# A change to a kernel

A Trainium2 kernel in raw Bass. Each change is traced through the code before it is run; then its result is given, and at the end why.

## The inputs

From the reference program:

~~~python
D_MODEL = 1024
BATCH = 1
SEQ = 512
DEPTH = 2
GRID_W = 64
CTX_LEN = 256
N_MIXERS = 2
N_RET = (DEPTH + 1) // 2
N_MLA = DEPTH // 2
EPS = 1e-6
ROPE_BASE = 10000.0
RET_HEADS = 4
RET_DK = D_MODEL // RET_HEADS
RET_DV = 2 * RET_DK
RET_VW = RET_HEADS * RET_DV
RET_CHUNK = 128
RET_IN = 2 * D_MODEL + 3 * RET_VW
MLA_HEADS = 8
MLA_NOPE = 128
MLA_ROPE = 64
MLA_QK = MLA_NOPE + MLA_ROPE
MLA_V = 128
MLA_Q_RANK = 384
MLA_KV_RANK = 256
MLA_IN = MLA_Q_RANK + MLA_KV_RANK + MLA_ROPE
ATTN_BLOCK = 128
N_EXPERTS = 64
TOP_K = 8
N_GROUPS = 8
TOPK_GROUPS = 4
EXPERT_FF = 256
SHARED_FF = 256
ROUTED_SCALE = 2.5
kernel_name = 'hybrid_retention_mla_moe_dit'
~~~

The reference program's inputs, by name, type and shape:

~~~text
x: float32 [1, 512, 1024]
c: float32 [1, 1024]
ctx: float32 [1, 256, 1024]
c_ctx: float32 [1024]
ada_w: float32 [2, 1024, 6144]
ada_b: float32 [2, 6144]
norm_mix: float32 [2, 1024]
norm_ffn: float32 [2, 1024]
ret_w_in: float32 [1, 1024, 8192]
ret_decay_f: float32 [1, 4]
ret_decay_b: float32 [1, 4]
ret_w_o: float32 [1, 2048, 1024]
mla_w_in: float32 [1, 1024, 704]
mla_q_a_norm: float32 [1, 384]
mla_w_q_b: float32 [1, 384, 1536]
mla_kv_a_norm: float32 [1, 256]
mla_w_kv_b: float32 [1, 256, 2048]
mla_q_norm: float32 [1, 192]
mla_k_norm: float32 [1, 192]
mla_w_o: float32 [1, 1024, 1024]
router_w: float32 [2, 1024, 64]
router_bias: float32 [2, 64]
exp_w_gu: float32 [2, 64, 1024, 512]
exp_w_down: float32 [2, 64, 256, 1024]
sh_w_gu: float32 [2, 1024, 512]
sh_w_down: float32 [2, 256, 1024]
~~~

## The kernel

This version passes the check below. Parts that the changes do not touch are left out, as marked.

~~~python
from contextlib import ExitStack
import numpy as np
import concourse.bass as bass
from concourse import mybir
ALU = mybir.AluOpType
ACT = mybir.ActivationFunctionType
AX_X = mybir.AxisListType.X
F32 = mybir.dt.float32
F32R = mybir.dt.float32r
BF16 = mybir.dt.bfloat16
U32 = mybir.dt.uint32
I32 = mybir.dt.int32
P = 128
D = 1024
KD = D // P
SEQ, CTX = 512, 256
TC, TL = CTX // P, SEQ // P
T = TC + TL
GRID_W = 64
EPS = 1e-6
H, DK, DV = 4, 256, 512
VW = H * DV
MH, NOPE, ROPE, MV = 8, 128, 64, 128
# ... lines 24 to 27 left out
FF = 256
ROUTED_SCALE = 2.5
NC = 512
# ... lines 31 to 34 left out
class Kit:
# ... lines 36 to 39 left out
    def sem(self, name):
        self.n += 1
        self.sems.append(self.nc.alloc_semaphore(f"{name}_{self.n}"))
        return self.sems[-1]
# ... lines 44 to 47 left out
    def sb(self, ctx, name, shape, dt=F32):
        self.n += 1
        return ctx.enter_context(self.nc.sbuf_tensor(f"{name}_{self.n}", shape, dt))
# ... lines 51 to 56 stand in the diff
    W = 6 * D
    RING = 4
    groups = W // NC // RING
    with ExitStack() as ctx:
        cond = k.sb(ctx, "cond", [P, 2, KD])
        silu = k.sb(ctx, "silu", [P, KD, 2])
        ring = k.sb(ctx, "ring", [P, RING, KD, NC])
        bias = k.sb(ctx, "bias", [2, depth * W])
        rows = k.sb(ctx, "rows", [2, depth * W])
        acc = k.ps(ctx, "acc", [P, RING, NC])
        cond_in, bias_in, silu_ready = k.sem("cond_in"), k.sem("bias_in"), k.sem("silu_ready")
        w_in = [k.sem(f"ada_w_in{j}") for j in range(RING)]
        slot_free, bank_free = k.sem("slot_free"), k.sem("bank_free")
        product, rows_ready, rows_out = k.sem("product"), k.sem("rows_ready"), k.sem("rows_out")
        block = ctx.enter_context(nc.Block())
# ... lines 72 to 87 left out
        def _(act):
            act.wait_ge(cond_in, 32)
            act.activation(silu[:].rearrange("p k s -> p s k"), cond[:], ACT.Silu).then_inc(silu_ready, 1)
        @block.tensor
        def _(pe):
            pe.wait_ge(silu_ready, 1)
            with pe.Fori(0, depth * groups) as g:
                for j in range(RING):
                    pe.wait_ge(w_in[j], 16 * (g + 1))
                    pe.wait_ge(bank_free, RING * g + j + 1)
                    for kk in range(KD):
                        mm = pe.matmul(acc[0:2, j, :], silu[:, kk, :], ring[:, j, kk, :],
                                       start=(kk == 0), stop=(kk == KD - 1))
                        if kk == KD - 1:
                            mm.then_inc(product, 1)
        @block.vector
        def _(dve):
            dve.sem_inc(bank_free, RING)
            dve.wait_ge(bias_in, 16)
            with dve.Fori(0, depth * groups) as g:
                for j in range(RING):
                    dve.wait_ge(product, RING * g + j + 1)
                    at = bass.ds((g * RING + j) * NC, NC)
                    dve.tensor_tensor(rows[:, at], acc[0:2, j, :], bias[:, at], ALU.add).then_inc(rows_ready, 1)
# ... lines 112 to 118 stand in the diff
    streams = sorted({int(t >= TC) for t in tiles})
    with ExitStack() as ctx:
        gain = k.sb(ctx, "gain", [P, D])
        scale = k.sb(ctx, "scale", [P, 2, D])
# ... lines 123 to 128 left out
        h = k.sb(ctx, "h", [P, 2, D])
        turned = k.ps(ctx, "turned", [P, 2, D])
# ... lines 131 to 137 stand in the diff
        def _(sp):
            if x_dram is not None:
                sp.dma_start(x_sb[:, 0:TC], x_dram[0].rearrange("b (t p) d -> p (b t) d", p=P)).then_inc(x_in, 16)
                sp.dma_start(x_sb[:, TC:T], x_dram[1].rearrange("b (t p) d -> p (b t) d", p=P)).then_inc(x_in, 16)
            sp.dma_start(gain[:], norm_w.partition_broadcast(P)).then_inc(rows_in, 16)
# ... lines 143 to 153 left out
        def _(act):
            if x_dram is not None:
                act.wait_ge(x_in, 32)
            for i, t in enumerate(tiles):
                if i:
                    act.wait_ge(squares, i)
                act.activation(square[:], x_sb[:, t], ACT.Square, accum_out=ms[:, t:t + 1]).then_inc(squares, 1)
            act.wait_ge(ms_ready, 1)
            act.activation(root[:, t0:T], mse[:, t0:T], ACT.Sqrt).then_inc(root_ready, 1)
            for i, t in enumerate(tiles):
                act.wait_ge(h_turned, i + 1)
                act.activation(hT[:, :, i * P:(i + 1) * P], turned[:, i % 2].rearrange("p (k m) -> p k m", k=KD),
# ... lines 166 to 171 stand in the diff
            dve.wait_ge(squares, n)
            dve.tensor_scalar(mse[:, t0:T], ms[:, t0:T], 1.0 / D, EPS, ALU.mult, ALU.add).then_inc(ms_ready, 1)
# ... lines 174 to 176 left out
            dve.wait_ge(scale_ready, len(streams))
            for i, t in enumerate(tiles):
                s = int(t >= TC)
                if i >= 2:
                    dve.wait_ge(h_turned, i - 1)
                    if h_dram is not None:
                        dve.wait_ge(h_out[i % 2], 16 * (i // 2))
# ... lines 184 to 195 stand in the diff
def reached(s, i):
# ... lines 197 to 207 stand in the diff
        tri = k.sb(ctx, "tri", [P, 2, P])
        dec = k.sb(ctx, "dec", [P, 2, H])
# ... lines 210 to 217 stand in the diff
        gate = x_sb[:].rearrange("p t (s n) -> p s t n", s=2)
# ... lines 219 to 227 left out
        qk_ps = [bank[:, 0], bank[:, 1]]
        vg_ps = [bank[:, 2], bank[:, 3]]
        turn_ps = [bank[:, 4], bank[:, 5]]
# ... lines 231 to 237 stand in the diff
        lg_step, tri_done, table_ready = k.sem("lg_step"), k.sem("tri_done"), k.sem("table_ready")
        scored, probs_ready = k.sem("scored"), k.sem("probs_ready")
# ... lines 240 to 248 stand in the diff
                sp.dma_start(cos[:], c["ret_cos"].rearrange("p (t a b n) -> p t a b n", t=TL, a=2, b=2)).then_inc(const_in, 16)
                sp.dma_start(sin[:], c["ret_sin"].rearrange("p (t a b n) -> p t a b n", t=TL, a=2, b=2)).then_inc(const_in, 16)
                sp.dma_start(rel[:], c["ret_rel"].rearrange("p (s n) -> p s n", s=2)).then_inc(const_in, 16)
                sp.dma_start(tri[:], c["ret_tri"].rearrange("p (s n) -> p s n", s=2)).then_inc(const_in, 16)
# ... lines 253 to 283 stand in the diff
                    pe.wait_ge(probs_ready, T * h + i - 1 + 1)
                js = range(TC) if i < TC else range(T)
# ... lines 286 to 299 left out
            def turn_o(h, i):
                pe.wait_ge(o_ready, T * h + i + 1 + 1)
                if i >= 2:
                    pe.wait_ge(oT_ready, T * h + i - 1 + 1)
                for j in range(4):
                    mm = pe.transpose(turn_ps[i % 2][:, j * P:(j + 1) * P], o[:, i % 2, j * P:(j + 1) * P], ident[:])
# ... lines 306 to 332 stand in the diff
                        scores(h, i + 1)
# ... lines 334 to 337 left out
        @block.scalar
# ... lines 339 to 371 stand in the diff
                        act.wait_ge(y_done, n + 1)
                        act.wait_ge(squares, n + 1)
                        act.activation(square[:], y_ps[s], ACT.Square, accum_out=ss[:, s:s + 1]).then_inc(squares, 1)
# ... lines 375 to 419 stand in the diff
                    if i >= 2:
# ... lines 421 to 438 left out
                for i in range(T):
# ... lines 440 to 454 left out
                    else:
# ... lines 456 to 480 stand in the diff
                sp.dma_start(x_sb[:, 0:TC], x_dram[0].rearrange("b (t p) d -> p (b t) d", p=P)).then_inc(x_in, 16)
                sp.dma_start(x_sb[:, TC:T], x_dram[1].rearrange("b (t p) d -> p (b t) d", p=P)).then_inc(x_in, 16)
# ... lines 483 to 512 stand in the diff
# ... lines 513 to 515 left out
    GU = 3
    streams = sorted({int(t >= TC) for t in tiles})
    with ExitStack() as ctx:
        w_gu = k.sb(ctx, "sh_gu", [P, KD, 2 * FF])
        w_down = k.sb(ctx, "sh_down", [P, K2, D])
        gate = k.sb(ctx, "gate", [P, 2, D])
# ... lines 522 to 524 left out
        gated = k.sb(ctx, "gated", [P, 2, D])
# ... lines 526 to 528 left out
        before = k.sb(ctx, "before", [P, P], BF16)
# ... lines 530 to 565 left out
        gu_ps = [bank[:, 2 + g] for g in range(GU)]
        turn_ps = bank[:, 5, 0:FF]
        y_ps = bank[:, 6:8].rearrange("p b n -> p (b n)")
        gu_in, down_in, gate_in = k.sem("gu_in"), k.sem("down_in"), k.sem("gate_in")
        gu_done, silu_ready, prod_ready, prod_turned, prodT_ready, y_done, gated_ready, x_ready = (
            k.sem(x) for x in ("gu_done", "silu_ready", "prod_ready", "prod_turned", "prodT_ready", "y_done", "gated_ready", "x_ready"))
# ... lines 572 to 575 left out
        block = ctx.enter_context(nc.Block())
        @block.sync
        def _(sp):
            sp.dma_start(rw[:], a["router_w"][layer].rearrange("(k p) e -> p k e", p=P)).then_inc(const_in, 16)
            sp.dma_start(bias[:], a["router_bias"][layer].partition_broadcast(P)).then_inc(const_in, 16)
            sp.dma_start(lower[:], c["lower"].rearrange("p (g f) -> p g f", g=NG)).then_inc(const_in, 16)
            sp.wait_ge(made, 1)
            sp.dma_start(book.table_dram.rearrange("(p b) o -> p (b o)", p=P), nowhere[:]).then_inc(table_zeroed, 16)
            sp.dma_start(w_gu[:], a["sh_w_gu"][layer].rearrange("(k p) n -> p k n", p=P)).then_inc(gu_in, 16)
            sp.dma_start(w_down[:], a["sh_w_down"][layer].rearrange("(k p) n -> p k n", p=P)).then_inc(down_in, 16)
            for s in streams:
                sp.dma_start(gate[:, s], mod_dram[s, layer][5 * D:6 * D].partition_broadcast(P)).then_inc(gate_in, 16)
            sp.wait_ge(expert_ready, 1)
            sp.dma_start(book.expert_dram, expert_i[:]).then_inc(expert_out, 16)
            sp.wait_ge(expert_out, 16)
# ... lines 591 to 753 left out
def experts(k, ident, layer, book, h_dram, y_dram):
    nc, a = k.nc, k.a
    K2 = FF // P
    HK = KD // 2
    with ExitStack() as ctx:
        raw_gu = k.sb(ctx, "raw_gu", [P, 2, HK, 2 * FF])
        raw_down = k.sb(ctx, "raw_down", [P, K2, D])
        gu_hi = k.sb(ctx, "gu_hi", [P, 2, KD, 2 * FF], F32R)
        gu_lo = k.sb(ctx, "gu_lo", [P, 2, KD, 2 * FF], F32R)
        down_hi = k.sb(ctx, "down_hi", [P, 2, K2, D], F32R)
        down_lo = k.sb(ctx, "down_lo", [P, 2, K2, D], F32R)
# ... lines 765 to 770 left out
        xT_hi = k.sb(ctx, "xT_hi", [P, 2, D], F32R)
        xT_lo = k.sb(ctx, "xT_lo", [P, 2, D], F32R)
        act_g = k.sb(ctx, "act_g", [P, FF])
        prod = k.sb(ctx, "prod", [P, FF])
        prodT_hi = k.sb(ctx, "prodT_hi", [P, FF], F32R)
        prodT_lo = k.sb(ctx, "prodT_lo", [P, FF], F32R)
        y = k.sb(ctx, "y", [P, 2, D])
        bank = k.ps(ctx, "bank", [P, 8, NC])
        turn_ps = bank[:, 0:2].rearrange("p b n -> p (b n)")
        gu_ps = [bank[:, 2], bank[:, 3]]
        small_ps = bank[:, 4, 0:FF]
        y_ps = bank[:, 6:8].rearrange("p b n -> p (b n)")
# ... lines 783 to 792 left out
        turned, xT_hi_ready, xT_ready, gu_done, silu_ready, prod_ready = (
            k.sem(x) for x in ("turned", "xT_hi_ready", "xT_ready", "gu_done", "silu_ready", "prod_ready"))
        prod_turned, prodT_hi_ready, prodT_ready, y_done, y_ready = (
            k.sem(x) for x in ("prod_turned", "prodT_hi_ready", "prodT_ready", "y_done", "y_ready"))
        block = ctx.enter_context(nc.Block())
# ... lines 798 to 827 left out
        def _(pool):
# ... lines 829 to 868 left out
            pool.sem_inc(passed, 1)
# ... lines 870 to 879 stand in the diff
                    pe.wait_ge(xT_ready, 2 * i + j)
                for kk in range(KD):
                    mm = pe.transpose(turn_ps[:, kk * P:(kk + 1) * P], rows[:, j, kk * P:(kk + 1) * P], ident[:])
                mm.then_inc(turned, 1)
            def gate_up(i, j):
# ... lines 885 to 887 left out
                for kk in range(KD):
# ... lines 889 to 895 stand in the diff
                for kk in range(K2):
                    mm = pe.transpose(small_ps[:, kk * P:(kk + 1) * P], prod[:, kk * P:(kk + 1) * P], ident[:])
                mm.then_inc(prod_turned, 1)
            def down(i, j):
# ... lines 900 to 903 left out
                for half in range(2):
# ... lines 905 to 911 stand in the diff
            for way in range(2):
                mm = pe.transpose(small_ps[:, way * book.blocks:(way + 1) * book.blocks], table_f[:, way],
                                  ident[0:book.blocks, 0:book.blocks])
# ... lines 915 to 1023 left out
def combine(k, layer, x_sb, tiles, book, y_dram, mod_dram):
# ... lines 1025 to 1027 left out
    RING = 4
    streams = sorted({int(t >= TC) for t in tiles})
    with ExitStack() as ctx:
        gate = k.sb(ctx, "gate", [P, 2, D])
        picked = k.sb(ctx, "picked", [P, RING, HALF, D])
        acc = k.sb(ctx, "acc", [P, D])
        gate_in, added = k.sem("gate_in"), k.sem("added")
        picked_in = [k.sem(f"picked_in{r}") for r in range(RING)]
        block = ctx.enter_context(nc.Block())
# ... lines 1037 to 1039 left out
        def _(sp):
            for s in streams:
                sp.dma_start(gate[:, s], mod_dram[s, layer][5 * D:6 * D].partition_broadcast(P)).then_inc(gate_in, 16)
            for t in range(n):
                for s in range(2):
                    m = 2 * t + s
                    if m >= RING:
                        sp.wait_ge(added, STEPS * ((m - RING) // 2) + HALF * (s + 1))
                    sp.dma_start(picked[:, m % RING], y_rows[t, s]).then_inc(picked_in[m % RING], 16)
# ... lines 1049 to 1073 left out
        self.slot = k.sb(ctx, "slot", [P, n, TOPK], U32)
# ... lines 1075 to 1083 left out
        h_dram = nc.dram_tensor(f"h_{layer}", [n * P, D], F32).ap()
        with ExitStack() as normed:
            hT = k.sb(normed, "hT", [P, KD, n * P])
# ... lines 1087 to 1099 left out
        w = k.sb(ctx, "w_in", [P, KD, MLA_IN])
# ... lines 1101 to 1103 left out
        cos = k.sb(ctx, "cos", [P, TL, 2, 2, ROPE // 4])
        sin = k.sb(ctx, "sin", [P, TL, 2, 2, ROPE // 4])
# ... lines 1106 to 1113 left out
        turn_ps = [bank[:, 4:6].rearrange("p b n -> p (b n)"), bank[:, 6:8].rearrange("p b n -> p (b n)")]
        w_in, rows_in = k.sem("w_in"), k.sem("rows_in")
        product, copied, squared = k.sem("product"), k.sem("copied"), k.sem("squared")
# ... lines 1117 to 1124 left out
        block = ctx.enter_context(nc.Block())
        @block.sync
        def _(sp):
            for half in range(2):
                ks = slice(half * KD // 2, (half + 1) * KD // 2)
                sp.dma_start(w[:, ks], a["mla_w_in"][0].rearrange("(k p) n -> p k n", p=P)[:, ks]).then_inc(w_in, 16)
            sp.dma_start(gq[:], a["mla_q_a_norm"][0].partition_broadcast(P)).then_inc(rows_in, 16)
            sp.dma_start(gkv[:], a["mla_kv_a_norm"][0].partition_broadcast(P)).then_inc(rows_in, 16)
            sp.dma_start(gkr[:], a["mla_k_norm"][0, NOPE:QK].partition_broadcast(P)).then_inc(rows_in, 16)
            sp.dma_start(cos[:], c["mla_cos"].rearrange("p (t a b n) -> p t a b n", t=TL, a=2, b=2)).then_inc(rows_in, 16)
            sp.dma_start(sin[:], c["mla_sin"].rearrange("p (t a b n) -> p t a b n", t=TL, a=2, b=2)).then_inc(rows_in, 16)
# ... lines 1136 to 1205 left out
def latent_up(k, qaT, kvaT, q_sb, kv_sb, rq, rk):
    nc, a = k.nc, k.a
    KQ, KK = QR // P, KVR // P
# ... lines 1209 to 1216 left out
        product, copied, squared, reduced = k.sem("product"), k.sem("copied"), k.sem("squared"), k.sem("reduced")
        mean_ready, root_ready, step = k.sem("mean_ready"), k.sem("root_ready"), k.sem("step")
        items = [("q", t) for t in range(TL)] + [("kv", t) for t in range(T)]
        block = ctx.enter_context(nc.Block())
        @block.sync
        def _(sp):
            sp.dma_start(wq[:], a["mla_w_q_b"][0].rearrange("(k p) n -> p k n", p=P)).then_inc(wq_in, 16)
            sp.dma_start(wkv[:], a["mla_w_kv_b"][0].rearrange("(k p) n -> p k n", p=P)).then_inc(wkv_in, 16)
# ... lines 1225 to 1287 left out
        cos = k.sb(ctx, "cos", [P, TL, 2, 2, ROPE // 4])
        sin = k.sb(ctx, "sin", [P, TL, 2, 2, ROPE // 4])
# ... lines 1290 to 1309 left out
        top_step, inv_step, attended, oT_ready = k.sem("top_step"), k.sem("inv_step"), k.sem("attended"), k.sem("oT_ready")
        block = ctx.enter_context(nc.Block())
# ... lines 1312 to 1317 left out
        def _(sp):
            sp.dma_start(gqn[:], a["mla_q_norm"][0, 0:NOPE].partition_broadcast(P)).then_inc(rows_in, 16)
            sp.dma_start(gqr[:], a["mla_q_norm"][0, NOPE:QK].partition_broadcast(P)).then_inc(rows_in, 16)
            sp.dma_start(gkn[:], a["mla_k_norm"][0, 0:NOPE].partition_broadcast(P)).then_inc(rows_in, 16)
            sp.dma_start(cos[:], c["mla_cos"].rearrange("p (t a b n) -> p t a b n", t=TL, a=2, b=2)).then_inc(rows_in, 16)
            sp.dma_start(sin[:], c["mla_sin"].rearrange("p (t a b n) -> p t a b n", t=TL, a=2, b=2)).then_inc(rows_in, 16)
# ... lines 1324 to 1338 left out
                    def head(x, lo, hi):
                        return x[:, :, bass.ds(h, 1), lo:hi].rearrange("p t o n -> p t (o n)")
# ... lines 1341 to 1513 left out
def latent_attention(k, ident, x_sb, mod_dram):
    with ExitStack() as ctx:
        oT = k.sb(ctx, "oT", [P, MH, SEQ])
        with ExitStack() as heads:
# ... lines 1518 to 1521 left out
            with ExitStack() as low:
                qaT = k.sb(low, "qaT", [P, QR // P, SEQ])
                kvaT = k.sb(low, "kvaT", [P, KVR // P, T * P])
                with ExitStack() as h:
                    hT = k.sb(h, "hT", [P, KD, T * P])
                    norm_modulate(k, ident, 1, 0, k.a["norm_mix"][1], mod_dram, list(range(T)), x_sb=x_sb, hT=hT)
# ... lines 1528 to 1534 stand in the diff
# ... lines 1535 to 1540 left out
    def rope(rot_dim):
        ang = np.stack(angles(rot_dim), 1).astype(np.float32)
        cos = np.repeat(np.cos(ang)[:, :, None, :], 2, axis=2)
        sin = np.sin(ang)[:, :, None, :] * np.array([-1, 1], np.float32)[None, None, :, None]
# ... lines 1545 to 1557 left out
def build(nc, a, consts, out, dbg=None):
    k = Kit(nc, a, consts)
    mod_dram = nc.dram_tensor("mod", [2, 2, 6 * D], F32).ap()
    y_dram = nc.dram_tensor("y", [T * TOPK * P, D], F32).ap()
    with ExitStack() as ctx:
        ident = k.sb(ctx, "ident", [P, P])
        ident_in = k.sem("ident_in")
        with nc.Block() as block:
            @block.sync
            def _(sp):
                sp.dma_start(ident[:], consts["ident"]).then_inc(ident_in, 16)
# ... lines 1569 to 1581 stand in the diff
        expert_layer(k, ident, 1, x_sb, list(range(TC, T)), mod_dram, y_dram)
        x_out = k.sem("x_out")
        with nc.Block() as block:
            @block.sync
            def _(sp):
                sp.dma_start(out[0].rearrange("(t p) d -> p t d", p=P), x_sb[:, TC:T]).then_inc(x_out, 16)
                sp.wait_ge(x_out, 16)
# ... lines 1589 to 1609 left out
~~~

## The check

Each version is built for the chip and then run in the instruction-level simulator with its race detector on. The run must end, and the outputs must be finite and agree with the reference within bounds. A version can fail by a data race, a semaphore race, a deadlock, NaN or inf, wrong values, a read of memory that it has not written, or a refusal by the build. The simulator fills memory that was never written with NaN and refuses most reads of bytes that still belong to an earlier tile.

## Change 1, to the kernel above

~~~diff
--- before.py
+++ after.py
@@ -51,6 +51,10 @@
     def ps(self, ctx, name, shape, dt=F32):
         self.n += 1
         return ctx.enter_context(self.nc.psum_tensor(f"{name}_{self.n}", shape, dt))
+def three_passes(pe, out, hi, lo, w_hi, w_lo, first, final):
+    pe.matmul(out, hi, w_hi, start=first, stop=False)
+    pe.matmul(out, hi, w_lo, start=False, stop=False)
+    return pe.matmul(out, lo, w_hi, start=False, stop=final)
 def conditioning(k, mod_dram):
     nc, a = k.nc, k.a
     depth = a["ada_w"].shape[0]
@@ -112,7 +116,7 @@
                     dve.wait_ge(rows_ready, RING * g + j + 1)
                     dve.sem_inc(bank_free, 1)
                     dve.sem_inc(slot_free, 1)
-def norm_modulate(k, ident, layer, which, norm_w, mod_dram, tiles, x_sb, hT, x_dram=None, h_dram=None):
+def norm_modulate(k, ident, layer, which, norm_w, mod_dram, tiles, x_sb, hT, hT_lo=None, x_dram=None, h_dram=None):
     nc, a = k.nc, k.a
     n = len(tiles)
     t0 = tiles[0]
@@ -131,7 +135,7 @@
         x_in, rows_in = k.sem("x_in"), k.sem("rows_in")
         squares, ms_ready, root_ready, rinv_ready = k.sem("squares"), k.sem("ms_ready"), k.sem("root_ready"), k.sem("rinv_ready")
         scale_ready, scaled, h_ready = k.sem("scale_ready"), k.sem("scaled"), k.sem("h_ready")
-        h_turned, hT_ready = k.sem("h_turned"), k.sem("hT_ready")
+        h_turned, hT_ready, lo_ready = k.sem("h_turned"), k.sem("hT_ready"), k.sem("lo_ready")
         h_out = [k.sem("h_out0"), k.sem("h_out1")]
         block = ctx.enter_context(nc.Block())
         @block.sync
@@ -166,6 +170,11 @@
                                ACT.Copy).then_inc(hT_ready, 1)
         @block.vector
         def _(dve):
+            def split(i):
+                dve.wait_ge(hT_ready, i + 1)
+                at = slice(i * P, (i + 1) * P)
+                dve.tensor_tensor(hT_lo[:, :, at], turned[:, i % 2].rearrange("p (k m) -> p k m", k=KD), hT[:, :, at].bitcast(F32),
+                                  ALU.subtract).then_inc(lo_ready, 1)
             dve.wait_ge(rows_in, 16 * (1 + 2 * len(streams)))
             for s in streams:
                 dve.scalar_tensor_tensor(scale[:, s], scale[:, s], 1.0, gain[:], ALU.add, ALU.mult).then_inc(scale_ready, 1)
@@ -184,12 +193,16 @@
                 dve.scalar_tensor_tensor(h[:, i % 2], x_sb[:, t], rinv[:, t:t + 1], scale[:, s], ALU.mult, ALU.mult).then_inc(scaled, 1)
                 dve.wait_ge(scaled, i + 1)
                 dve.tensor_tensor(h[:, i % 2], h[:, i % 2], shift[:, s], ALU.add).then_inc(h_ready, 1)
+                if hT_lo is not None and i:
+                    split(i - 1)
+            if hT_lo is not None:
+                split(n - 1)
         @block.tensor
         def _(pe):
             for i in range(n):
                 pe.wait_ge(h_ready, i + 1)
                 if i >= 2:
-                    pe.wait_ge(hT_ready, i - 1)
+                    pe.wait_ge(hT_ready if hT_lo is None else lo_ready, i - 1)
                 for kk in range(KD):
                     mm = pe.transpose(turned[:, i % 2, kk * P:(kk + 1) * P], h[:, i % 2, kk * P:(kk + 1) * P], ident[:])
                 mm.then_inc(h_turned, 1)
@@ -197,11 +210,14 @@
     if s == 0:
         return list(range(i + 1))
     return list(range(i, TC)) if i < TC else list(range(TC)) + list(range(i, T))
-def retention(k, ident, hT, oT, x_sb):
+def retention(k, ident, hT, hT_lo, oT_dram, x_sb):
     nc, a, c = k.nc, k.a, k.c
     w_in = a["ret_w_in"][0].rearrange("(k p) n -> p k n", p=P)
     with ExitStack() as ctx:
-        ring = k.sb(ctx, "w", [P, 2, KD, NC])
+        raw = k.sb(ctx, "w", [P, 2, KD, DK])
+        w_hi = k.sb(ctx, "w_hi", [P, 2, KD, DK], F32R)
+        w_lo = k.sb(ctx, "w_lo", [P, 2, KD, DK], F32R)
+        oT = k.sb(ctx, "oT", [P, 4, T * P])
         cos = k.sb(ctx, "cos", [P, TL, 2, 2, 64])
         sin = k.sb(ctx, "sin", [P, TL, 2, 2, 64])
         rel = k.sb(ctx, "rel", [P, 2, T * P])
@@ -210,8 +226,8 @@
         lgp = k.sb(ctx, "lgp", [P, 2, H])
         lg = k.sb(ctx, "lg", [P, 2, H])
         decay = k.sb(ctx, "decay", [P, 2, T * P])
-        qk = k.sb(ctx, "qk", [P, 2, NC])
-        rot = k.sb(ctx, "rot", [P, 2, 2, 2, 64])
+        qk = k.sb(ctx, "qk", [P, 2, DK])
+        rot = k.sb(ctx, "rot", [P, 2, 2, 64])
         qT = k.sb(ctx, "qT", [P, 2, T * P])
         kT = k.sb(ctx, "kT", [P, 2, T * P])
         v = k.sb(ctx, "v", [P, T, DV])
@@ -231,7 +247,8 @@
         score_ps = [bank[:, 0:2].rearrange("p b n -> p (b n)"), bank[:, 2:4].rearrange("p b n -> p (b n)")]
         y_ps = [bank[:, 6], bank[:, 7]]
         const_in, dec_in = k.sem("const_in"), k.sem("dec_in")
-        w_qk, w_v, w_gf, w_gb = (k.sem(x) for x in ("w_qk", "w_v", "w_gf", "w_gb"))
+        w_in_raw = [k.sem("w_in0"), k.sem("w_in1")]
+        w_hi_ready, w_ready, oT_out = k.sem("w_hi_ready"), k.sem("w_ready"), k.sem("oT_out")
         weighed = k.sem("weighed")
         qk_done, qk_read, vg_done, vg_read = k.sem("qk_done"), k.sem("qk_read"), k.sem("vg_done"), k.sem("vg_read")
         rope_step, qk_ready, qk_turned, qkT_ready = k.sem("rope_step"), k.sem("qk_ready"), k.sem("qk_turned"), k.sem("qkT_ready")
@@ -240,9 +257,11 @@
         y_done, squares, ms_ready, root_ready, rinv_ready = (k.sem(x) for x in ("y_done", "squares", "ms_ready", "root_ready", "rinv_ready"))
         read_ready, o_ready, o_turned, oT_ready = k.sem("read_ready"), k.sem("o_ready"), k.sem("o_turned"), k.sem("oT_ready")
         block = ctx.enter_context(nc.Block())
-        VG = 3 * T
-        wv = w_in[:, :, 2 * D:].rearrange("p k (s h n) -> p s h k n", s=3, h=H)
-        wqk = w_in[:, :, 0:2 * D].rearrange("p k (s h n) -> p s h k n", s=2, h=H)
+        PIECES = 8
+        QU = 2 * T
+        VG = 6 * T
+        w_qk = w_in[:, :, 0:2 * D].rearrange("p k (s h n) -> p s h k n", s=2, h=H)
+        w_vg = w_in[:, :, 2 * D:].rearrange("p k (s h f n) -> p s f h k n", s=3, h=H, f=2)
         @block.sync
         def _(sp):
             with nc.allow_non_contiguous_dma(reason="small constants"):
@@ -253,31 +272,29 @@
                 sp.dma_start(dec[:, 0], a["ret_decay_f"][0].partition_broadcast(P)).then_inc(dec_in, 16)
                 sp.dma_start(dec[:, 1], a["ret_decay_b"][0].partition_broadcast(P)).then_inc(dec_in, 16)
                 with sp.Fori(0, H) as h:
-                    sp.wait_ge(vg_done, VG * h + 1)
-                    for s in range(2):
-                        sp.dma_start(ring[:, 0, :, s * DK:(s + 1) * DK], wqk[:, s, h]).then_inc(w_qk, 16)
-                    sp.dma_start(ring[:, 1], wv[:, 0, h]).then_inc(w_v, 16)
-                    sp.wait_ge(qk_done, T * (h + 1))
-                    sp.dma_start(ring[:, 0], wv[:, 1, h]).then_inc(w_gf, 16)
-                    sp.wait_ge(vg_done, VG * h + T + 1)
-                    sp.dma_start(ring[:, 1], wv[:, 2, h]).then_inc(w_gb, 16)
+                    for piece in range(PIECES):
+                        sp.wait_ge(w_ready, PIECES * h + piece + 1)
+                        w = w_qk[:, piece, h] if piece < 2 else w_vg[:, piece // 2 - 1, piece % 2, h]
+                        sp.dma_start(raw[:, piece % 2], w).then_inc(w_in_raw[piece % 2], 16)
+            sp.wait_ge(oT_out, 16 * (H + 1))
         @block.tensor
         def _(pe):
             for opened in (vg_done, qk_turned, o_turned):
                 pe.sem_inc(opened, 1)
             def project(out, slot, t):
                 for kk in range(KD):
-                    mm = pe.matmul(out, hT[:, kk, t * P:(t + 1) * P], ring[:, slot, kk, :],
-                                   start=(kk == 0), stop=(kk == KD - 1))
+                    at = slice(t * P, (t + 1) * P)
+                    mm = three_passes(pe, out, hT[:, kk, at], hT_lo[:, kk, at], w_hi[:, slot, kk], w_lo[:, slot, kk],
+                                      kk == 0, kk == KD - 1)
                 return mm
-            def turn_qk(h, t):
-                pe.wait_ge(qk_ready, T * h + t + 1)
-                if t >= 2:
-                    pe.wait_ge(qkT_ready, 2 * (T * h + t - 1))
+            def turn_qk(h, u):
+                pe.wait_ge(qk_ready, QU * h + u + 1)
+                if u >= 2:
+                    pe.wait_ge(qkT_ready, QU * h + u - 1)
                 else:
                     pe.wait_ge(oT_ready, T * h + 1)
-                for j in range(4):
-                    mm = pe.transpose(turn_ps[t % 2][:, j * P:(j + 1) * P], qk[:, t % 2, j * P:(j + 1) * P], ident[:])
+                for j in range(2):
+                    mm = pe.transpose(turn_ps[u % 2][:, j * P:(j + 1) * P], qk[:, u % 2, j * P:(j + 1) * P], ident[:])
                 mm.then_inc(qk_turned, 1)
             def scores(h, i):
                 if i >= 2:
@@ -306,27 +323,26 @@
                 mm.then_inc(o_turned, 1)
             with pe.Fori(0, H) as h:
                 pe.wait_ge(probs_ready, T * h + 1)
-                for ci, (w_sem, w_count) in enumerate(((w_qk, 2), (w_v, 1), (w_gf, 1), (w_gb, 1))):
-                    pe.wait_ge(w_sem, 16 * w_count * (h + 1))
+                for piece in range(PIECES):
+                    pe.wait_ge(w_ready, PIECES * h + piece + 1 + 2)
                     for t in range(T):
-                        if ci == 0:
-                            if t >= 2:
-                                pe.wait_ge(qk_read, T * h + t - 1)
-                            mm = project(qk_ps[t % 2], 0, t)
-                            mm.then_inc(qk_done, 1)
-                            if t >= 1:
-                                turn_qk(h, t - 1)
+                        if piece < 2:
+                            u = piece * T + t
+                            if u >= 2:
+                                pe.wait_ge(qk_read, QU * h + u - 1)
+                            project(qk_ps[u % 2][:, 0:DK], piece % 2, t).then_inc(qk_done, 1)
+                            if u >= 1:
+                                turn_qk(h, u - 1)
                         else:
-                            m = (ci - 1) * T + t
+                            m = (piece - 2) * T + t
                             if m >= 2:
                                 pe.wait_ge(vg_read, VG * h + m - 1)
-                            mm = project(vg_ps[m % 2], ci % 2, t)
-                            mm.then_inc(vg_done, 1)
+                            project(vg_ps[m % 2][:, 0:DK], piece % 2, t).then_inc(vg_done, 1)
                             if m == 0:
-                                turn_qk(h, T - 1)
-                pe.wait_ge(qkT_ready, 2 * T * (h + 1))
+                                turn_qk(h, QU - 1)
+                pe.wait_ge(qkT_ready, QU * (h + 1))
                 pe.wait_ge(vg_read, VG * (h + 1))
-                pe.wait_ge(qk_read, T * (h + 1))
+                pe.wait_ge(qk_read, QU * (h + 1))
                 scores(h, 0)
                 for i in range(T):
                     if i + 1 < T:
@@ -339,33 +355,44 @@
         def _(act):
             for opened in (squares, oT_ready):
                 act.sem_inc(opened, 1)
+            act.sem_inc(oT_out, 16)
             act.wait_ge(dec_in, 32)
             act.activation(lgp[:], dec[:], ACT.Exp).then_inc(lg_step, 1)
             act.wait_ge(const_in, 64)
             act.wait_ge(lg_step, 2)
-            with act.Fori(0, H) as h:
+            def split(n, slot):
+                act.wait_ge(w_in_raw[slot], 8 * (n + 2 - slot))
+                act.activation(w_hi[:, slot], raw[:, slot], ACT.Copy).then_inc(w_hi_ready, 1)
+            def head(h, more):
                 act.wait_ge(probs_ready, T * h + 1)
                 for s in range(2):
                     act.activation(decay[:, s], rel[:, s], ACT.Exp, scale=lg[:, s, bass.ds(h, 1)]).then_inc(table_ready, 1)
-                for t in range(T):
-                    act.wait_ge(qk_turned, T * h + t + 1 + 1)
-                    at = slice(t * P, (t + 1) * P)
-                    turned = turn_ps[t % 2].rearrange("p (s d n) -> p s d n", s=2, d=2)
-                    act.activation(qT[:, :, at], turned[:, 0], ACT.Copy).then_inc(qkT_ready, 1)
-                    act.activation(kT[:, :, at], turned[:, 1], ACT.Copy, scale=DK ** -0.5).then_inc(qkT_ready, 1)
-                for m in range(VG):
-                    t = m % T
-                    act.wait_ge(vg_done, VG * h + m + 1 + 1)
-                    if m < T:
-                        if m == 0:
-                            act.wait_ge(o_ready, T * h + 1)
-                        act.activation(v[:, t], vg_ps[m % 2], ACT.Copy).then_inc(vg_read, 1)
-                    else:
-                        act.activation(gate[:, m // T - 1, t], vg_ps[m % 2], ACT.Silu).then_inc(vg_read, 1)
-                def copy_oT(h, i):
+                for piece in range(PIECES):
+                    for t in range(T):
+                        if piece < 2:
+                            u = piece * T + t
+                            act.wait_ge(qk_turned, QU * h + u + 1 + 1)
+                            dst, scale = (qT, 1.0) if piece == 0 else (kT, DK ** -0.5)
+                            act.activation(dst[:, :, t * P:(t + 1) * P], turn_ps[u % 2][:, 0:DK].rearrange("p (d n) -> p d n", d=2),
+                                           ACT.Copy, scale=scale).then_inc(qkT_ready, 1)
+                            continue
+                        m = (piece - 2) * T + t
+                        act.wait_ge(vg_done, VG * h + m + 1 + 1)
+                        half = slice(piece % 2 * DK, (piece % 2 + 1) * DK)
+                        if piece < 4:
+                            if m == 0:
+                                act.wait_ge(o_ready, T * h + 1)
+                            act.activation(v[:, t, half], vg_ps[m % 2][:, 0:DK], ACT.Copy).then_inc(vg_read, 1)
+                        else:
+                            act.activation(gate[:, piece // 2 - 2, t, half], vg_ps[m % 2][:, 0:DK], ACT.Silu).then_inc(vg_read, 1)
+                    if piece + 2 < PIECES or more:
+                        split(PIECES * h + piece + 2, piece % 2)
+                def copy_oT(i):
                     act.wait_ge(o_turned, T * h + i + 1 + 1)
-                    act.activation(oT[:, bass.ds(h * 4, 4), i * P:(i + 1) * P],
-                                   turn_ps[i % 2].rearrange("p (d n) -> p d n", d=4), ACT.Copy).then_inc(oT_ready, 1)
+                    if i == 0:
+                        act.wait_ge(oT_out, 16 * (h + 1))
+                    act.activation(oT[:, :, i * P:(i + 1) * P], turn_ps[i % 2].rearrange("p (d n) -> p d n", d=4),
+                                   ACT.Copy).then_inc(oT_ready, 1)
                 for i in range(T):
                     for s in range(2):
                         n = 2 * (T * h + i) + s
@@ -375,45 +402,59 @@
                         act.wait_ge(ms_ready, n + 1)
                         act.activation(root[:, s:s + 1], mse[:, s:s + 1], ACT.Sqrt).then_inc(root_ready, 1)
                     if i >= 1:
-                        copy_oT(h, i - 1)
-                copy_oT(h, T - 1)
+                        copy_oT(i - 1)
+                copy_oT(T - 1)
+                act.wait_ge(oT_ready, T * (h + 1) + 1)
+                act.dma_start(oT_dram[bass.ds(h, 1)].rearrange("o p d n -> p (o d) n"), oT[:]).then_inc(oT_out, 16)
+            split(0, 0)
+            split(1, 1)
+            with act.Fori(0, H - 1) as h:
+                head(h, more=True)
+            head(H - 1, more=False)
         @block.vector
         def _(dve):
+            def split(slot, n):
+                dve.wait_ge(w_hi_ready, n + 1)
+                dve.tensor_tensor(w_lo[:, slot], raw[:, slot], w_hi[:, slot].bitcast(F32), ALU.subtract).then_inc(w_ready, 1)
             for opened in (probs_ready, read_ready, o_ready):
                 dve.sem_inc(opened, 1)
+            dve.sem_inc(w_ready, 2)
             dve.wait_ge(const_in, 64)
             dve.wait_ge(lg_step, 1)
             dve.tensor_scalar(lg[:], lgp[:], -1.0, None, ALU.mult).then_inc(lg_step, 1)
-            with dve.Fori(0, H) as h:
+            def head(h, more):
                 for s in range(2):
                     dve.wait_ge(table_ready, 2 * h + s + 1)
                     at = slice((T - 1) * P, T * P) if s == 0 else slice(0, P)
                     dve.tensor_tensor(decay[:, s, at], decay[:, s, at], tri[:, s], ALU.mult).then_inc(tri_done, 1)
-                for t in range(T):
-                    n = T * h + t
-                    dve.wait_ge(qk_done, n + 1)
-                    if t >= 2:
-                        dve.wait_ge(qk_turned, n - 1 + 1)
-                    else:
-                        dve.wait_ge(qk_turned, T * h + 1)
-                    if t < TC:
-                        dve.tensor_copy(qk[:, t % 2], qk_ps[t % 2]).then_inc(qk_ready, 1)
+                for piece in range(PIECES):
+                    for t in range(T if piece < 2 else 0):
+                        u = piece * T + t
+                        n = QU * h + u
+                        dve.wait_ge(qk_done, n + 1)
+                        if u >= 2:
+                            dve.wait_ge(qk_turned, n - 1 + 1)
+                        else:
+                            dve.wait_ge(qk_turned, QU * h + 1)
+                        if t < TC:
+                            dve.tensor_copy(qk[:, u % 2], qk_ps[u % 2][:, 0:DK]).then_inc(qk_ready, 1)
+                            dve.wait_ge(qk_ready, n + 1)
+                            dve.sem_inc(qk_read, 1)
+                            continue
+                        m = 2 * TL * h + TL * piece + t - TC
+                        src = qk_ps[u % 2][:, 0:DK].rearrange("p (a b n) -> p a b n", a=2, b=2)
+                        dst = qk[:, u % 2].rearrange("p (a b n) -> p a b n", a=2, b=2)
+                        lt = t - TC
+                        dve.tensor_tensor(dst, src, cos[:, lt], ALU.mult).then_inc(rope_step, 1)
+                        for b in range(2):
+                            dve.tensor_tensor(rot[:, :, b], src[:, :, 1 - b], sin[:, lt, :, b], ALU.mult).then_inc(rope_step, 1)
+                        dve.wait_ge(rope_step, 3 * (m + 1))
+                        dve.sem_inc(qk_read, 1)
+                        dve.tensor_tensor(qk[:, u % 2], qk[:, u % 2], rot[:].rearrange("p a b n -> p (a b n)"),
+                                          ALU.add).then_inc(qk_ready, 1)
                         dve.wait_ge(qk_ready, n + 1)
-                        dve.sem_inc(qk_read, 1)
-                        continue
-                    m = TL * h + t - TC
-                    src = qk_ps[t % 2].rearrange("p (s a b n) -> p s a b n", s=2, a=2, b=2)
-                    dst = qk[:, t % 2].rearrange("p (s a b n) -> p s a b n", s=2, a=2, b=2)
-                    lt = t - TC
-                    for s in range(2):
-                        dve.tensor_tensor(dst[:, s], src[:, s], cos[:, lt], ALU.mult).then_inc(rope_step, 1)
-                        for b in range(2):
-                            dve.tensor_tensor(rot[:, s, :, b], src[:, s, :, 1 - b], sin[:, lt, :, b], ALU.mult).then_inc(rope_step, 1)
-                    dve.wait_ge(rope_step, 6 * (m + 1))
-                    dve.sem_inc(qk_read, 1)
-                    dve.tensor_tensor(qk[:, t % 2], qk[:, t % 2], rot[:].rearrange("p s a b n -> p (s a b n)"),
-                                      ALU.add).then_inc(qk_ready, 1)
-                    dve.wait_ge(qk_ready, n + 1)
+                    if piece + 2 < PIECES or more:
+                        split(piece % 2, PIECES * h + piece + 2)
                 def weigh(h, i):
                     n = T * h + i
                     dve.wait_ge(scored, n + 1)
@@ -456,25 +497,44 @@
                         dve.wait_ge(o_turned, T * h + 1)
                     dve.tensor_tensor(o[:, i % 2], read[:, 0], read[:, 1], ALU.add).then_inc(o_ready, 1)
                     dve.wait_ge(o_ready, n + 1 + 1)
-def project_out(k, oT, kt, w, gate_row, mod_dram, x_sb, tiles, x_dram=None):
+            split(0, 0)
+            split(1, 1)
+            with dve.Fori(0, H - 1) as h:
+                head(h, more=True)
+            head(H - 1, more=False)
+def project_out(k, kt, w, gate_row, mod_dram, x_sb, tiles, oT=None, oT_dram=None, x_dram=None):
     nc = k.nc
     n = len(tiles)
+    KP = 4
+    pieces = kt // KP
     streams = sorted({int(t >= TC) for t in tiles})
     with ExitStack() as ctx:
-        w_sb = k.sb(ctx, "wo", [P, 2, kt, NC])
+        raw_w = k.sb(ctx, "raw_wo", [P, KP, NC])
+        raw_o = k.sb(ctx, "raw_oT", [P, KP, n * P]) if oT is None else None
+        w_hi, w_lo = k.sb(ctx, "wo_hi", [P, 2, KP, NC], F32R), k.sb(ctx, "wo_lo", [P, 2, KP, NC], F32R)
+        o_hi, o_lo = k.sb(ctx, "oT_hi", [P, kt, n * P], F32R), k.sb(ctx, "oT_lo", [P, kt, n * P], F32R)
         gate = k.sb(ctx, "gate", [P, 2, D])
         gated = k.sb(ctx, "gated", [P, 2, NC])
-        acc = k.ps(ctx, "acc", [P, 4, NC])
-        w_in = [k.sem("wo_in0"), k.sem("wo_in1")]
+        acc = k.ps(ctx, "acc", [P, 8, NC])
+        w_in, o_in = k.sem("wo_in"), k.sem("oT_in")
+        w_hi_ready, w_ready, o_hi_ready, o_split = (k.sem(x) for x in ("w_hi_ready", "w_ready", "o_hi_ready", "o_split"))
         x_in, gate_in = k.sem("x_in"), k.sem("gate_in")
-        product, gated_ready, x_ready = k.sem("product"), k.sem("gated_ready"), k.sem("x_ready")
+        product, w_used, gated_ready, x_ready = k.sem("product"), k.sem("w_used"), k.sem("gated_ready"), k.sem("x_ready")
         block = ctx.enter_context(nc.Block())
+        def o_piece(q):
+            return raw_o[:] if oT is None else oT[:, q * KP:(q + 1) * KP]
         @block.sync
         def _(sp):
             for j in range(2):
-                for part in range(2):
-                    half = slice(part * kt // 2, (part + 1) * kt // 2)
-                    sp.dma_start(w_sb[:, j, half], w.rearrange("(k p) n -> p k n", p=P)[:, half, j * NC:(j + 1) * NC]).then_inc(w_in[j], 16)
+                for q in range(pieces):
+                    m = j * pieces + q
+                    if m:
+                        sp.wait_ge(w_ready, m)
+                    sp.dma_start(raw_w[:], w.rearrange("(k p) n -> p k n", p=P)[:, q * KP:(q + 1) * KP, j * NC:(j + 1) * NC]).then_inc(w_in, 16)
+                    if j == 0 and oT is None:
+                        if q:
+                            sp.wait_ge(o_split, q)
+                        sp.dma_start(raw_o[:], oT_dram[q]).then_inc(o_in, 16)
             for s in streams:
                 sp.dma_start(gate[:, s], mod_dram[s, gate_row[0]][gate_row[1] * D:(gate_row[1] + 1) * D].partition_broadcast(P)).then_inc(gate_in, 16)
             if x_dram is not None:
@@ -483,30 +543,66 @@
         @block.tensor
         def _(pe):
             for j in range(2):
-                pe.wait_ge(w_in[j], 32)
-                for i in range(n):
-                    m = j * n + i
-                    if m >= 4:
-                        pe.wait_ge(gated_ready, m - 3)
-                    for kk in range(kt):
-                        mm = pe.matmul(acc[:, m % 4], oT[:, kk, i * P:(i + 1) * P], w_sb[:, j, kk, :],
-                                       start=(kk == 0), stop=(kk == kt - 1))
-                    mm.then_inc(product, 1)
+                for q in range(pieces):
+                    slot = (j * pieces + q) % 2
+                    pe.wait_ge(w_ready, j * pieces + q + 1)
+                    if j == 0:
+                        pe.wait_ge(o_split, q + 1)
+                    for i in range(n):
+                        m = j * n + i
+                        if q == 0 and m >= 8:
+                            pe.wait_ge(gated_ready, m - 7)
+                        at = slice(i * P, (i + 1) * P)
+                        for kk in range(q * KP, (q + 1) * KP):
+                            mm = three_passes(pe, acc[:, m % 8], o_hi[:, kk, at], o_lo[:, kk, at], w_hi[:, slot, kk % KP], w_lo[:, slot, kk % KP],
+                                              kk == 0, kk == kt - 1)
+                        if q == pieces - 1:
+                            mm.then_inc(product, 1)
+                    if q < pieces - 1:
+                        mm.then_inc(w_used, 1)
+        @block.scalar
+        def _(act):
+            for m in range(2 * pieces):
+                act.wait_ge(w_in, 16 * (m + 1))
+                if m >= 2:
+                    j, q = divmod(m - 2, pieces)
+                    if q == pieces - 1:
+                        act.wait_ge(product, (j + 1) * n)
+                    else:
+                        act.wait_ge(w_used, j * (pieces - 1) + q + 1)
+                act.activation(w_hi[:, m % 2], raw_w[:], ACT.Copy).then_inc(w_hi_ready, 1)
+                if m < pieces:
+                    if oT is None:
+                        act.wait_ge(o_in, 16 * (m + 1))
+                    act.activation(o_hi[:, m * KP:(m + 1) * KP], o_piece(m), ACT.Copy).then_inc(o_hi_ready, 1)
         @block.vector
         def _(dve):
-            dve.wait_ge(gate_in, 16 * len(streams))
-            if x_dram is not None:
-                dve.wait_ge(x_in, 32)
-            for j in range(2):
+            def split(m):
+                dve.wait_ge(w_hi_ready, m + 1)
+                dve.tensor_tensor(w_lo[:, m % 2], raw_w[:], w_hi[:, m % 2].bitcast(F32), ALU.subtract).then_inc(w_ready, 1)
+                if m < pieces:
+                    dve.wait_ge(o_hi_ready, m + 1)
+                    at = slice(m * KP, (m + 1) * KP)
+                    dve.tensor_tensor(o_lo[:, at], o_piece(m), o_hi[:, at].bitcast(F32), ALU.subtract).then_inc(o_split, 1)
+            def add(j):
                 at = slice(j * NC, (j + 1) * NC)
                 for i, t in enumerate(tiles):
                     m = j * n + i
                     dve.wait_ge(product, m + 1)
                     if m >= 2:
                         dve.wait_ge(x_ready, m - 1)
-                    dve.tensor_tensor(gated[:, m % 2], acc[:, m % 4], gate[:, int(t >= TC), at], ALU.mult).then_inc(gated_ready, 1)
+                    dve.tensor_tensor(gated[:, m % 2], acc[:, m % 8], gate[:, int(t >= TC), at], ALU.mult).then_inc(gated_ready, 1)
                     dve.wait_ge(gated_ready, m + 1)
                     dve.tensor_tensor(x_sb[:, t, at], x_sb[:, t, at], gated[:, m % 2], ALU.add).then_inc(x_ready, 1)
+            for m in range(pieces + 1):
+                split(m)
+            dve.wait_ge(gate_in, 16 * len(streams))
+            if x_dram is not None:
+                dve.wait_ge(x_in, 32)
+            add(0)
+            for m in range(pieces + 1, 2 * pieces):
+                split(m)
+            add(1)
 def route(k, ident, layer, hT, x_sb, tiles, book, mod_dram):
     nc, a, c = k.nc, k.a, k.c
     n = len(tiles)
@@ -870,10 +966,6 @@
         @block.tensor
         def _(pe):
             last = last_pair(pe)
-            def three(dst, hi, lo, w_hi, w_lo, first, final):
-                pe.matmul(dst, hi, w_hi, start=first, stop=False)
-                pe.matmul(dst, hi, w_lo, start=False, stop=False)
-                return pe.matmul(dst, lo, w_hi, start=False, stop=final)
             def turn_rows(i, j, first=False):
                 pe.wait_ge(rows_in[j], 16 * (i + 1))
                 if not first:
@@ -889,7 +981,7 @@
                     if kk == HK:
                         pe.wait_ge(gu_ready[1], b + 1)
                     x_at = slice(kk * P, (kk + 1) * P)
-                    mm = three(gu_ps[j], xT_hi[:, j, x_at], xT_lo[:, j, x_at], gu_hi[:, j, kk], gu_lo[:, j, kk], kk == 0, kk == KD - 1)
+                    mm = three_passes(pe, gu_ps[j], xT_hi[:, j, x_at], xT_lo[:, j, x_at], gu_hi[:, j, kk], gu_lo[:, j, kk], kk == 0, kk == KD - 1)
                 mm.then_inc(gu_done, 1)
             def turn_prod(i, j):
                 pe.wait_ge(prod_ready, 2 * i + j + 1)
@@ -905,7 +997,7 @@
                     at = slice(half * NC, (half + 1) * NC)
                     for kk in range(K2):
                         x_at = slice(kk * P, (kk + 1) * P)
-                        mm = three(y_ps[:, at], prodT_hi[:, x_at], prodT_lo[:, x_at], down_hi[:, j, kk, at], down_lo[:, j, kk, at],
+                        mm = three_passes(pe, y_ps[:, at], prodT_hi[:, x_at], prodT_lo[:, x_at], down_hi[:, j, kk, at], down_lo[:, j, kk, at],
                                    kk == 0, kk == K2 - 1)
                 mm.then_inc(y_done, 1)
             pe.wait_ge(table_f_ready, 1)
@@ -1528,7 +1620,7 @@
                     latent_down(k, ident, hT, qaT, kvaT, krT)
                 latent_up(k, qaT, kvaT, q_sb, kv_sb, rq, rk)
             attention(k, ident, q_sb, kv_sb, rq, rk, krT, oT)
-        project_out(k, oT, MH, k.a["mla_w_o"][0], (1, 2), mod_dram, x_sb, list(range(TC, T)))
+        project_out(k, MH, k.a["mla_w_o"][0], (1, 2), mod_dram, x_sb, list(range(TC, T)), oT=oT)
 def shape_constants():
     out = {"ident": np.eye(P, dtype=np.float32)}
     def angles(rot_dim):
@@ -1569,13 +1661,12 @@
                 sp.wait_ge(ident_in, 16)
         conditioning(k, mod_dram)
         x_sb = k.sb(ctx, "x", [P, T, D])
-        with ExitStack() as first:
-            oT = k.sb(first, "oT", [P, VW // P, T * P])
-            with ExitStack() as mixer:
-                hT = k.sb(mixer, "hT", [P, KD, T * P])
-                norm_modulate(k, ident, 0, 0, a["norm_mix"][0], mod_dram, list(range(T)), x_sb, hT, x_dram=(a["ctx"], a["x"]))
-                retention(k, ident, hT, oT, x_sb)
-            project_out(k, oT, VW // P, a["ret_w_o"][0], (0, 2), mod_dram, x_sb, list(range(T)), x_dram=(a["ctx"], a["x"]))
+        oT_dram = nc.dram_tensor("oT", [H, P, 4, T * P], F32).ap()
+        with ExitStack() as mixer:
+            hT, hT_lo = k.sb(mixer, "hT_hi", [P, KD, T * P], F32R), k.sb(mixer, "hT_lo", [P, KD, T * P], F32R)
+            norm_modulate(k, ident, 0, 0, a["norm_mix"][0], mod_dram, list(range(T)), x_sb, hT, hT_lo, x_dram=(a["ctx"], a["x"]))
+            retention(k, ident, hT, hT_lo, oT_dram, x_sb)
+        project_out(k, VW // P, a["ret_w_o"][0], (0, 2), mod_dram, x_sb, list(range(T)), oT_dram=oT_dram, x_dram=(a["ctx"], a["x"]))
         expert_layer(k, ident, 0, x_sb, list(range(T)), mod_dram, y_dram)
         k.recycle_semaphores()
         latent_attention(k, ident, x_sb, mod_dram)
~~~

### Trace

1. The diff, hunk by hunk.
 - `three_passes`: a module-level helper that issues three accumulating matmuls.
 - `norm_modulate`: new parameter `hT_lo`, semaphore `lo_ready`, a DVE `split`, and a PE wait that switches to `lo_ready`.
 - `retention` buffers: `ring` and the full `oT` go; `raw`, `w_hi`, `w_lo` (each [P,2,8,256]) and `oT` [P,4,768] come; `qk` and `rot` halve.
 - `retention` semaphores: `w_in_raw`, `w_hi_ready`, `w_ready`, `oT_out` replace the four weight semaphores. Each head has 8 pieces of width 256, with QU=12 and VG=36.
 - `retention` bodies: SP, PE, ACT and DVE are reworked; ACT stores `oT` to DRAM per head.
 - `project_out`: pieces of KP=4, a single `raw_w`, a single `raw_o`, hi/lo splits, 8 PSUM banks, and a new ACT body.
 - `experts`: `three` becomes `three_passes`.
 - Callers: `oT_dram`, `hT_lo`, and keyword `oT`.

2. `norm_modulate`: may PE overwrite `turned[:, i % 2]` before DVE reads it? For i=2 PE waits `lo_ready` 1, which is `split(0)`; for i=5 it waits 4, which is `split(3)`. `split(i)` waits `hT_ready` i+1, so ACT and DVE do not read that pair of banks together. DVE calls `split(i - 1)` after producing h of tile i; the last trip, `split(5)`, waits `hT_ready` 6, which needs only h of tile 5. PE at i=2 needs `split(0)`, issued after h of tile 1. No cycle. The DVE takes one PSUM and one SBUF input, which is legal.

3. `retention` weight counts. `split(n, slot)` on ACT waits `8 * (n + 2 - slot)`: n=0 gives 16, n=1 gives 16, n=2 gives 32, n=9 (slot 1) gives 80, the fifth load of slot 1. SP waits `w_ready` at 8h+piece+1. With the seed of 2, piece 2 of head 0 waits 3, meaning subtraction 0 is finished and `raw[:, 0]` is free. PE waits 8h+piece+3, so piece 0 waits for subtraction 0. Last head: piece 7 waits 34, the seed plus 32 subtractions. The counts agree.

4. May ACT overwrite `w_hi` while PE still reads it? After piece 0 ACT has waited for `qk_turned` of u=5. That transpose comes after project(6) on PE, hence after every matmul of piece 0, and TensorE completes matmuls in program order by the Trainium skill (TensorE: Matmul & The Clock Gate). For vg pieces ACT has waited for `vg_done` of the last tile. DVE's `w_lo` write follows `w_hi_ready`.

5. Can this pipeline stall? ACT at u=5 needs `turn_qk(h, 5)`, issued after project(6) in piece 1, whose weights are n=1, split already. At u=11 it needs piece 2, whose weights n=2 are split after piece 0. DVE calls `split(piece % 2, ...)` at the end of each piece, in the same n order as ACT. At h=3 pieces 6 and 7 skip both splits on both engines. It advances.

6. Rope and turns. `m = 2*TL*h + TL*piece + t - TC` gives 0..3, then 4..7, then 8 for h=1, and the wait is `3 * (m + 1)`: three increments per m. `turn_qk` at u=2 waits `qkT_ready` QU*h+1, the copy of u=0. ACT makes one copy per u. DVE reuses `qk[:, u % 2]` after `qk_turned` n, which with the seed of 1 means u-2 is turned. Consistent.

7. `oT` store. ACT waits `oT_ready` T*(h+1)+1 before the DMA, and `copy_oT(0)` waits `oT_out` 16*(h+1): 16 at h=0 (the seed), 32 at h=1 (the first store landed). SP ends on 16*5=80, the seed plus four stores. Later reads of `oT_dram` come after that.

8. Space. In `retention` 83 KiB go (oT 48, ring 32, qk 2, rot 1) and 84 KiB come (hT_lo 24, raw, w_hi and w_lo 48, oT 12). A growth of 1 KiB; the total cannot be formed because some buffers are left out. `project_out` for retention: x 24, raw_w 8, raw_o 12, w 32, o 96, gate 8, gated 4, ident 0.5, about 184.5 KiB against about 208 usable. `acc` takes all 8 banks, one 2 KiB bank per m.

9. `project_out` ACT and PE counts, kt=16, so pieces=4 and m runs 0..7. ACT m=4: divmod(2,4)=(0,2), `w_used` 3. m=5: (0,3), `product` 6. m=6: (1,0), `w_used` 4. m=7: (1,1), `w_used` 5. PE increments `w_used` three times per j. Banks: j=0 uses 0..5, j=1 uses 6, 7, 0..3, guarded by `gated_ready` m-7. Each accumulation group has a bank to itself, so `start` clears no other group.

10. `project_out` SP against DVE. SP waits `sp.wait_ge(w_ready, m)` before every reload of `raw_w`. `w_ready` has no seed here; its only increment is in DVE's `split(m)`. Trips: m=1 waits 1 (split 0), m=4 waits 4 (split 3), m=5 waits 5 (split 4), m=6 waits 6 (split 5). The gate loads, `sp.dma_start(gate[:, s], ...).then_inc(gate_in, 16)`, and the `x_in` loads stand after the whole `for j in range(2)` loop, so after m=7.

11. DVE runs `for m in range(pieces + 1): split(m)`, that is splits 0..4, bringing `w_ready` to 5. Then comes `dve.wait_ge(gate_in, 16 * len(streams))`, value 32, and `x_in` 32, then `add(0)`, and only then `range(pieces + 1, 2 * pieces)`, where split(5) stands. Could `gate_in` already be met? Only SP increments it, below the m loop. SP stands at m=6 wanting `w_ready` 6; DVE stands at `gate_in` with `w_ready` at 5. SP waits for split(5), split(5) waits for `gate_in`, `gate_in` waits for SP. No other engine increments either. The cycle closes on every schedule.

12. The same lines for MLA: kt=8, pieces=2, m=0..3. SP's highest wait is `w_ready` 3, which is split(2), within `range(pieces + 1)`. The gate loads are reached, so the cycle is particular to the retention call, which comes first.

13. The `experts` rename: argument order matches `three`, and its calls are updated. The callers pass `hT_lo` in its new place, and the MLA caller uses the keyword `oT`.

14. Weighing. The retention path appears ordered, with the small unsummed SBUF growth the only thing that could be met sooner. The cycle between SP's `w_ready` 6 and DVE's `gate_in` 32 in the first `project_out` is certain on every schedule. The forecast is a hang there.

Verdict before the run: it deadlocks (chance of passing: 3 in 100).

### Result

The version deadlocked.

~~~text
DeadlockException: Deadlock detected!
simulate(): machine quiescent with 40 timeline(s) still parked — deadlock:
  core 0 I-3422: parked on SemWait { wait: SyncWait { sync_type: semaphore, id: 160, ant_name: Some("w_ready_116"), wait_mode: sem_ge_imm, wait_value: Some(6), wait_reg: None }, receive_overhead_ns: 0 }
  core 0 I-3753: parked on SemWait { wait: SyncWait { sync_type: semaphore, id: 167, ant_name: Some("gated_ready_123"), wait_mode: sem_ge_imm, wait_value: Some(1), wait_reg: None }, receive_overhead_ns: 29 }
~~~

## Trying a fix

Steps 10 and 11 found it: I-3422, `w_ready_116` at 6, is SP's reload at m=6. The `gated_ready_123` wait for 1 is PE at j=1, m=8, starved because DVE never begins `add(0)`. SP must issue the `gate_in` and `x_in` loads before its weight loop.

~~~diff
--- before.py
+++ after.py
@@ -526,4 +526,9 @@
         @block.sync
         def _(sp):
+            for s in streams:
+                sp.dma_start(gate[:, s], mod_dram[s, gate_row[0]][gate_row[1] * D:(gate_row[1] + 1) * D].partition_broadcast(P)).then_inc(gate_in, 16)
+            if x_dram is not None:
+                sp.dma_start(x_sb[:, 0:TC], x_dram[0].rearrange("b (t p) d -> p (b t) d", p=P)).then_inc(x_in, 16)
+                sp.dma_start(x_sb[:, TC:T], x_dram[1].rearrange("b (t p) d -> p (b t) d", p=P)).then_inc(x_in, 16)
             for j in range(2):
                 for q in range(pieces):
@@ -536,9 +541,4 @@
                             sp.wait_ge(o_split, q)
                         sp.dma_start(raw_o[:], oT_dram[q]).then_inc(o_in, 16)
-            for s in streams:
-                sp.dma_start(gate[:, s], mod_dram[s, gate_row[0]][gate_row[1] * D:(gate_row[1] + 1) * D].partition_broadcast(P)).then_inc(gate_in, 16)
-            if x_dram is not None:
-                sp.dma_start(x_sb[:, 0:TC], x_dram[0].rearrange("b (t p) d -> p (b t) d", p=P)).then_inc(x_in, 16)
-                sp.dma_start(x_sb[:, TC:T], x_dram[1].rearrange("b (t p) d -> p (b t) d", p=P)).then_inc(x_in, 16)
         @block.tensor
         def _(pe):
~~~

The hoisted loads wait for nothing, so `gate_in` and `x_in` reach 32 while SP continues. DVE runs splits 0 to 4, `add(0)`, then split 5, which lifts `w_ready` to 6; splits 6 and 7 follow from `w_used` 4 and 5. Counts and space are unchanged, and `x_sb` is otherwise touched here only after the `x_in` wait. The remaining risk is a fault hidden behind the hang, in the MLA call or in the final values. Chance of passing: 88 in 100.

The patched version passed the check.

The pass confirms that the hang is gone and that no further fault lay behind it in this check; the patched version was not run on a chip. The patch cures the fault and gives up no part of the change; SP only issues its first weight load behind the `gate` and `x_sb` loads. "SP must issue [...] before its weight loop" is too strict: any place ahead of the m=6 wait breaks the cycle.

## Why change 1 failed

The deciding rule comes from the code: SP issues in program order, and the increment that would free it lies behind its own later DMAs. Before the change no weight load in `project_out` waited on DVE, so SP always reached the loads that stood last. A chip would hang too; the Trainium skill (Debugging Trainium Hangs) lists unsatisfiable semaphore waits as a cause (not run there).

The trace in hindsight. The forecast of the hang was right. Steps 10 and 11 decided it and hold. Step 8 left the `retention` space total open; the run got past the build and reached `project_out`, which settles that doubt. Step 12, that the MLA call with 2 pieces escapes the cycle, rested on the code alone when the first run stopped earlier. The patched version ran that call to its end, with the loads moved there too, so it does not test the old order. The trace named no second fault, and the patched version showed none.

To carry over. When a load queue gains waits on a consumer's progress, list what that consumer waits for before its next increment, and check that the same queue has issued those DMAs before it stops. Run it for the largest piece count: here 2 pieces escaped and 4 did not.
